# A change to a kernel

A Trainium2 kernel in raw Bass. Each change is traced through the code before it is run; then its result is given, and at the end why.

## The inputs

From the reference program:

~~~python
D_MODEL = 1024
BATCH = 1
SEQ = 256
DEPTH = 2
GRID_W = 64
CTX_LEN = 256
N_EVEN = (DEPTH + 1) // 2
N_ODD = DEPTH // 2
DN_ALPHA = (2 * DEPTH) ** 0.25
DN_BETA = (8 * DEPTH) ** -0.25
LN_EPS = 1e-6
D_FF = 2816
HY_W = D_MODEL // 2
HY_ORDER = 2
HY_IN = (HY_ORDER + 1) * HY_W
HY_EMB = 33
HY_FO = 64
HY_TARGET = 1e-2
HY_FAST = 0.3
HY_SLOW = 1.5
RW_W = D_MODEL - HY_W
RW_N = 64
RW_H = RW_W // RW_N
RW_DECAY_LORA = 64
RW_A_LORA = 64
RW_GATE_LORA = 128
RW_GN_EPS = 64e-5
RW_IN = 3 * RW_W + 2 * RW_DECAY_LORA + 2 * RW_A_LORA + RW_GATE_LORA
EV_IN = HY_IN + RW_IN
GLA_H = 4
GLA_DK = D_MODEL // 2
GLA_DV = D_MODEL
GLA_HK = GLA_DK // GLA_H
GLA_HV = GLA_DV // GLA_H
GLA_GATE_LORA = 16
GLA_NORMALIZER = 16.0
GLA_CHUNK = 64
GLA_EPS = 1e-5
OD_IN = 2 * GLA_DK + 2 * GLA_DV + 2 * GLA_GATE_LORA
kernel_name = "hyena_rwkv7_gla_prefix_trunk"
~~~

The reference program's inputs, by name, type and shape:

~~~text
x: float32 [1, 256, 1024]
c: float32 [1, 1024]
ctx: float32 [1, 256, 1024]
c_ctx: float32 [1024]
ada_w: float32 [2, 1024, 9216]
ada_b: float32 [2, 9216]
ln_g: float32 [2, 3, 1024]
ln_b: float32 [2, 3, 1024]
ffn_wg: float32 [2, 2, 1024, 2816]
ffn_wu: float32 [2, 2, 1024, 2816]
ffn_wd: float32 [2, 2, 2816, 1024]
ev_w_in: float32 [1, 1024, 3456]
ev_w_out: float32 [1, 1024, 1024]
hy_conv_w: float32 [1, 3, 1536]
hy_conv_b: float32 [1, 1536]
hy_f_w1: float32 [1, 33, 64]
hy_f_b1: float32 [1, 64]
hy_f_freq1: float32 [1, 64]
hy_f_w2: float32 [1, 64, 64]
hy_f_b2: float32 [1, 64]
hy_f_freq2: float32 [1, 64]
hy_f_w3: float32 [1, 64, 2048]
hy_skip: float32 [1, 2, 512]
rw_mu: float32 [1, 1920]
rw_w0: float32 [1, 2, 512]
rw_w_up: float32 [1, 2, 64, 512]
rw_a0: float32 [1, 2, 512]
rw_a_up: float32 [1, 2, 64, 512]
rw_g_up: float32 [1, 128, 512]
rw_k_k: float32 [1, 512]
rw_k_a: float32 [1, 512]
rw_r_k: float32 [1, 8, 64]
rw_gn_g: float32 [1, 512]
rw_gn_b: float32 [1, 512]
od_w_in: float32 [1, 1024, 3104]
od_w_out: float32 [1, 1024, 1024]
gla_g_up: float32 [1, 2, 16, 512]
gla_g_b: float32 [1, 2, 512]
gla_norm_g: float32 [1, 256]
~~~

## The kernel

This version passes the check below. Parts that the changes do not touch are left out, as marked.

~~~python
import math
from contextlib import ExitStack
import numpy as np
import concourse.bass as bass
from concourse import mybir
F32 = mybir.dt.float32
F32R = mybir.dt.float32r
U8 = mybir.dt.uint8
ALU = mybir.AluOpType
ACT = mybir.ActivationFunctionType
P = 128
D = 1024
KT = D // P
SEG = 256
NT = 2 * SEG
DEPTH = 2
F = 2816
FT = F // P
GRID_W = 64
ROWS = SEG // GRID_W
ALPHA = (2 * DEPTH) ** 0.25
LN_EPS = 1e-6
HW = 512
CT = HW // P
ZT = 27
HY_EMB, HY_FO = 33, 64
GN_EPS = 64e-5
GLA_EPS = 1e-5
GLA_N = 16.0
HK, HV = 128, 256
DECAY = math.exp(-0.5)
R = 2
PIECE = 1024
PIECES = 4
EVEN_PIECES = [4] * 6 + [3]
ODD_PIECES = [4, 1, 4, 4, 4, 4, 4]
FA = 12
SLOT = 4096
SUBS = 3 * DEPTH
Z_RING = 6
ARENA = 45568
LEVELS = 7
AC = 384
AN = 3 * D // AC
ADA_IN = {0: (1, 2), 2: (3, 4), 3: (5, None)}
ADA_AFTER = ((2, 3, 4, 5, 6, 7, 8, 9), (1, 2, 3, 4, 5, 6, 7, 8))
ADA_START = (40448, 0, 3072, 6144, 9216, 12288, 18688, 21760)
PAR = {}
def _columns():
    at = 0
# ... lines 51 to 53 left out
    at = P
# ... lines 55 to 57 left out
    at = 2 * P
# ... lines 59 to 63 left out
M_UP, M_LO, M_STRICT, M_GLA = 0, LEVELS, 2 * LEVELS, 2 * LEVELS + 4
def constants():
    i = np.arange(P)
    row, col = i[:, None], i[None, :]
# ... lines 68 to 73 left out
    same = row // 64 == col // 64
# ... lines 75 to 103 left out
NMASK = 2 * LEVELS + 6
def _round_bits(x, bits):
    e = math.floor(math.log2(abs(x)))
    s = 2.0 ** (bits - 1 - e)
    return math.floor(x * s) / s
TWO_PI = 2 * math.pi
PI_A = _round_bits(TWO_PI, 10)
PI_B = _round_bits(TWO_PI - PI_A, 11)
PI_C = TWO_PI - PI_A - PI_B
MAGIC = 1.5 * 2.0 ** 23
# ... lines 114 to 134 left out
def program(nc, A, K, out):
    chunks, piece0, arrival, holder = plan()
    with ExitStack() as ctx:
        def sb(name, n, dt=F32, parts=P):
            return ctx.enter_context(nc.sbuf_tensor(name, [parts, n], dt))
# ... lines 140 to 157 left out
        def rounded(name, at, n):
            return nc.alloc_sbuf_tensor_at(name, [P, n], F32R, offset=base + 4 * at)
# ... lines 160 to 167 left out
        psum = ctx.enter_context(nc.psum_tensor("psum", [P, 8, 512], F32))
# ... lines 169 to 178 left out
        bank = [psum[:, b, :] for b in range(8)]
# ... lines 180 to 183 left out
        def S(name):
            if name not in sems:
                sems[name] = ctx.enter_context(nc.semaphore(name))
            return sems[name]
        def col(name, i=0):
            return par[:, PAR[name] + i:PAR[name] + i + 1]
        def slot(n):
            return arena[:, (n % R) * SLOT:(n % R + 1) * SLOT]
        def split_hi(q):
            return w_hi[:, (q % PIECES) * PIECE:(q % PIECES + 1) * PIECE]
        def split_lo(q):
            return w_lo[:, (q % PIECES) * PIECE:(q % PIECES + 1) * PIECE]
        SPAN = 2 * (AN - 1) + 32
        scp = rs[:, 0:KT * SPAN]
        def ada_buf(g, c):
            at = 36864 if g else ADA_START[c]
            return arena[:, at:at + KT * AC].rearrange("p (k n) -> p k n", k=KT)
        def ada_rows(g):
            at = 36864 + KT * AC if g else 24832
            return arena[:, at:at + AC]
        def ada_bank(g):
            return bank[4 if g else 2]
        class Count:
            n = 0
            def step(self):
                self.n += 1
                return 1
# ... lines 211 to 248 left out
        state = arena[:, 42496:43008].rearrange("p (d c v) -> p d c v", d=2, c=CT)
        gate, kk = arena[:, 43008:45056], arena[:, 16384:18432]
        ar = arena[:, 0:4096].rearrange("p (d c e a t) -> p d c e a t", d=2, c=CT, e=2, a=2)
        bk = arena[:, 18432:20480].rearrange("p (d c a t) -> p d c a t", d=2, c=CT, a=2)
        bkt = arena[:, 4096:6144].rearrange("p (d a c) -> p d a c", d=2, a=2)
        nm = arena[:, 6144:10240].rearrange("p (d h a t) -> p d h a t", d=2, h=4, a=4)
        tu = arena[:, 10240:12288].rearrange("p (d a h t) -> p d a h t", d=2, a=2, h=4)
        zs = arena[:, 12288:13312].rearrange("p (d h t) -> p d h t", d=2, h=4)
        xs = arena[:, 13312:14336].rearrange("p (d a h v) -> p d a h v", d=2, a=2, h=4)
        vt = arena[:, 14336:16384].rearrange("p (b c) -> p b c", b=4)
        decays = [[arena[:, 38912 + 512 * i:39424 + 512 * i].rearrange("p (c t) -> p c t", c=CT) for i in range(3)],
                  [at.rearrange("p (c t) -> p c t", c=CT) for at in (tmp[:, 0:512], tmp[:, 512:1024],
# ... lines 261 to 263 left out
        def blocks(ap, m, which):
            lead = " ".join("abc"[:len(ap.shape) - 2])
            return ap.rearrange(f"p {lead} (g s m) -> p {lead} g s m", s=2, m=m)[(slice(None),) * (len(ap.shape)) + (which,)]
        def packed(ap, m):
            return ap.rearrange("p (g m) -> p g m", m=m)
# ... lines 269 to 290 left out
        def piece_at(phase, g, q):
            if phase == "odd_in" and q >= 4:
                return chunks[phase, g][1 + (q - 1) // 4 if q > 4 else 1], (q - 5) % 4 if q > 4 else 0
            return chunks[phase, g][q // 4], q % 4
        def piece_src(phase, g, q):
            n, at = piece_at(phase, g, q)
            s_ = slot(n)
            if phase.startswith("up"):
                return s_.rearrange("p (a k f) -> p a k f", a=2, k=KT)[:, at % 2, :, (at // 2) * P:(at // 2 + 1) * P]
            if phase.startswith("down"):
                return s_[:, at * D:(at + 1) * D]
            if phase == "odd_in" and q == 4:
                return s_[:, 0:KT * P].rearrange("p (k n) -> p k n", k=KT)
            cols = 384 if phase == "even_in" and q >= 24 else 512
            v_ = s_[:, 0:KT * cols].rearrange("p (k n) -> p k n", k=KT)
            if phase == "odd_in" and 9 <= q < 17:
                return v_[:, (at % 2) * 4:(at % 2 + 1) * 4, (at // 2) * 256:(at // 2 + 1) * 256]
            return v_[:, :, at * P:(at + 1) * P]
        def piece_shape(buf, src):
            if len(src.shape) == 2:
                return buf
            return buf.rearrange("p (k n) -> p k n", k=src.shape[1])
        def chunk_of(d, j):
            return j if d == 0 else j ^ 1
        def n_bank(d, cc, q):
            return (2, 3, 4, 5)[2 * cc + q] if d == 0 else (0, 1, 6, 7)[2 * cc + q]
        XCHUNK = lambda d, n: n if d == 0 else 3 - n
        def segments(g):
            return (0, 1) if g < 4 else (1,)
        U_BASE = [KT * (g + (g > 1) + (g > 4)) for g in range(SUBS)]
        FFN = (0, 2, 3, 5)
        LAST = 4
        def tile_at(g, p):
            return (KT - 1 - p, KT - 1 - p) if g in FFN else (p, (3 - p) % KT)
        def stat_banks(g):
            return [bank[tile_at(g, p)[1]] for p in range(3)]
        stat_sum = arena[:, 39936:40448]
        def when_freed():
            at, downs = [], 0
            for g in range(SUBS):
                if g in FFN:
                    f = FFN.index(g)
                    for t0, t1 in ((0, FA), (FA, FT)):
                        at += [(name, FT * f + t + 1) for t in range(t0, t1) for name in ("gate_mm", "gu_ready")]
                        n = t1 - t0
                        last = LAST if t0 else 1
                        at += [("split_used", downs + i + 1) for i in range(n - last)]
# ... lines 338 to 351 left out
        def _(sp):
            def free(n):
                if holder[n]:
                    sp.wait_ge(S("chunk_split"), holder[n])
            def load_ada(g, c):
                w = A["ada_w"][g // 3].rearrange("(k p) n -> p k n", p=P)
                if g and (g, c) != (1, 0):
                    sp.wait_ge(S("ada_used"), AN * g + c)
                at = 3 * D * (g % 3) + AC * c
                sp.dma_start(ada_buf(g, c), w[:, :, at:at + AC]).then_inc(S(f"ada_in{c}"), 16)
            def load_up(phase, g, c0, c):
                l, i = g // 3, (g % 3) // 2
                n = chunks[phase, g][c]
                dst = slot(n).rearrange("p (a k f) -> p a k f", a=2, k=KT)
                free(n)
                for a_, w in enumerate((A["ffn_wg"], A["ffn_wu"])):
                    sp.dma_start(dst[:, a_], w[l, i].rearrange("(k p) f -> p k f", p=P)
                                 [:, :, (c0 + c) * 256:(c0 + c + 1) * 256]).then_inc(S(f"slot{n % R}"), 16)
            def load_down(phase, g, k0, k1, c):
                wd = A["ffn_wd"][g // 3, (g % 3) // 2].rearrange("(k p) d -> p k d", p=P)
                n, k = chunks[phase, g][c], k0 + 4 * c
                m = min(4, k1 - k)
                free(n)
                sp.dma_start(slot(n)[:, 0:m * D].rearrange("p (k d) -> p k d", k=m),
                             wd[:, k:k + m, :]).then_inc(S(f"slot{n % R}"), 16)
            def load_cols(phase, g, w, blocks_, c0=0):
                v = w.rearrange("(k p) n -> p k n", p=P)
                for c, (at, m) in enumerate(blocks_, c0):
                    n = chunks[phase, g][c]
                    free(n)
                    sp.dma_start(slot(n)[:, 0:KT * m].rearrange("p (k n) -> p k n", k=KT),
                                 v[:, :, at:at + m]).then_inc(S(f"slot{n % R}"), 16)
# ... lines 384 to 427 left out
            EVEN = [(512 * c, min(512, ZT * P - 512 * c)) for c in range(7)]
            ODD = [(512, 512), (2048, 128), (0, 512), (1024, 512), (1536, 512), (2080, 512), (2592, 512)]
# ... lines 430 to 455 left out
        def _(act):
            def load(name, dst, src):
                act.dma_start(dst, src).then_inc(S(name), 16)
            load("ld_ident", ident[:, :], K["k_ident"])
            l0 = [("ada_b", 0, 72, A["ada_b"][0:1].rearrange("l (t p) -> (l t) p", p=P), 0),
# ... lines 461 to 504 left out
            def ada_out(g):
                act.wait_ge(S("ada_used"), AN * (g + 1))
                act.activation(ada_rows(g), ada_bank(g)[:, 0:AC], ACT.Copy).then_inc(S("ada_row"), 1)
            def hi(phase, g, q):
                n, pc, src = piece_at(phase, g, q)[0], piece0[phase, g] + q, piece_src(phase, g, q)
                act.wait_ge(S(f"slot{n % R}"), arrival[n])
                if pc >= PIECES:
                    act.wait_ge(S(freed[pc - PIECES][0]), freed[pc - PIECES][1])
                else:
                    act.wait_ge(S("ada_used"), 6)
                act.activation(piece_shape(split_hi(pc), src), src, ACT.Copy).then_inc(S("hi_done"), 1)
            def first_pieces(g, from_, to):
                phase = "even_in" if g == 1 else "odd_in" if g == 4 else "up_a"
                for q in range(from_, to):
                    hi(phase, g, q)
            def filter_out(o):
                act.wait_ge(S("filt_dft"), o + 1)
                for i, b in ((0, 0), (1, 1), (2, 3), (3, 4), (4, 0)):
                    act.activation(kf[:, o, i], bank[b], ACT.Copy).then_inc(S("kf_done"), 1)
                act.wait_ge(S("kf_done"), 6 * o + 5)
                act.activation(kf[0:1, o, 4], bank[5][0:1], ACT.Copy).then_inc(S("kf_done"), 1)
# ... lines 526 to 546 left out
            def h_affine(g):
                T0 = 0 if g < 4 else SEG
                for k in range(KT):
                    act.wait_ge(S("normed"), KT * g + k + 1)
                    act.activation(hv[:, k, T0:NT], hv[:, k, T0:NT], ACT.Identity, scale=col("ln_g", 8 * g + k),
                                   bias=col("ln_b", 8 * g + k)).then_inc(S("h_ready"), 1)
            def ffn_silu(g):
                f = FFN.index(g)
                TN = NT if g < 5 else SEG
                def silu(t):
                    jf = t % 2
                    act.wait_ge(S("gu_ready"), FT * f + t + 1)
                    if FT * f + t >= 2:
                        act.wait_ge(S("hid"), FT * f + t - 1)
                    act.activation(tmp[:, jf * NT:jf * NT + TN], bank[2 * jf][:, 0:TN], ACT.Silu)\
                       .then_inc(S("silu"), 1)
# ... lines 563 to 595 left out
            def out_hi(g, src, k, TN):
                act.activation(uhv[:, k, 0:TN], src[:, 0:TN], ACT.Copy).then_inc(S("u_hi"), 1)
            def even_mixer():
# ... lines 599 to 601 left out
                def turned(n):
                    if n == 0:
                        act.wait_ge(S("chunk_split"), chunks["even_in", 1][5] + 1)
                    act.wait_ge(S("hy_turned"), n + 1)
                    act.activation((vtok, x1tok)[n % 2][:, n // 2], bank[Z_RING + n % 2], ACT.Copy).then_inc(S("vtok"), 1)
# ... lines 607 to 640 left out
                for b in range(4):
                    act.wait_ge(S("v_turned"), b + 1)
                    act.activation(vt[:, b], bank[4 + b], ACT.Copy).then_inc(S("vt"), 1)
                def decays_of(j):
                    for d in range(2):
# ... lines 646 to 666 left out
                for j in range(4):
                    for hf in range(2):
# ... lines 669 to 671 left out
                        for lv in range(1, LEVELS):
                            m = 1 << lv
                            for d in range(2):
                                act.wait_ge(S("z_mm"), 2 * (LEVELS * gi + lv) + d + 1)
                                act.activation(blocks(zs[:, d].rearrange("p h t -> p (h t)"), m, d),
                                               blocks(bank[d], m, d), ACT.Copy).then_inc(S("zs"), 1)
                            if hf == 0 and lv in (2, 4):
                                d = lv // 2 - 1
                                for q in range(2):
                                    act.wait_ge(S("bk_turned"), 4 * j + 2 * d + q + 1)
                                    act.activation(bkt[:, d, q], bank[6 + q], ACT.Copy).then_inc(S("bkt"), 1)
                        for d in range(2):
                            act.wait_ge(S("x_mm"), 2 * gi + d + 1)
                            for q in range(2):
                                dst = xs[:, d, 0].rearrange("p (c q) v -> p q c v", q=2)[:, q]
                                ins = act.activation(dst, bank[2 * d + q][:, 0:128].rearrange("p (c v) -> p c v", c=2),
                                                     ACT.Copy)
                            ins.then_inc(S("xs"), 1)
                act.wait_ge(S("state_new"), 16)
                for k in range(CT):
# ... lines 692 to 795 left out
        def _(pe):
            def mm(dst, w, x, first_, last):
                return pe.matmul(dst, w, x, start=first_, stop=last, skip_group_check=True)
            pe.wait_ge(S("ld_ident"), 16)
# ... lines 800 to 804 left out
            for k in range(KT):
# ... lines 806 to 810 left out
                ins.then_inc(S("tok_turned"), 1)
            def mm3(dst, wh, wl, xh, xl, first_, last):
                mm(dst, wh, xh, first_, False)
                mm(dst, wh, xl, False, False)
                return mm(dst, wl, xh, False, last)
# ... lines 816 to 831 left out
            def ada_turn(g):
                pe.wait_ge(S("ada_row"), g + 1)
                for t in range(AC // P):
                    at = AC + 2 * AN * t
                    ins = mm(ada_bank(g)[:, at:at + 2 * AN], ada_rows(g)[:, t * P:(t + 1) * P], sel[:, :], True, True)
                ins.then_inc(S("ada_turned"), 1)
            def ada(g, c):
                pe.wait_ge(S(f"ada_in{c}"), 16 * (g + 1))
                w = ada_buf(g, c)
                for k in range(KT):
                    at, lo = 32 * (k % 4), SPAN * k + 2 * (AN - 1 - c)
                    ins = mm(ada_bank(g)[at:at + 32, 0:AC], scp[:, lo:lo + 32], w[:, k],
                             c == 0 and k < 4, c == AN - 1 and k >= 4)
                ins.then_inc(S("ada_used"), 1)
            def taps_of(o):
                pe.wait_ge(S("taps_free"), o + 1)
                for dr in range(2):
                    for a in range(2):
                        ins = mm(bank[4 + 2 * dr + a], h2[:, a * P:(a + 1) * P],
                                 w3[:, (2 * o + dr) * HW:(2 * o + dr + 1) * HW], True, True)
                ins.then_inc(S("filt_taps"), 1)
            def response_of(o):
                pe.wait_ge(S("taps"), o + 1)
                if o:
                    pe.wait_ge(S("kf_done"), 6 * o)
                for a in range(2):
                    st, en = a == 0, a == 1
                    mm(bank[0], dft[:, a, 0:P], taps[:, 0, a], st, en)
                    mm(bank[1], dft[:, a, P:2 * P], taps[:, 0, a], st, en)
                    mm(bank[3], sin0[:, a], tap_m[:, a], st, en)
                    mm(bank[4], dft[:, a, 3 * P:4 * P], tap_m[:, a], st, en)
                    ins = mm(bank[5][0:1], dft[:, a, 2 * P:2 * P + 1], taps[:, 0, a], st, en)
                ins.then_inc(S("filt_dft"), 1)
            pe.wait_ge(S("h_ready"), KT)
            pe.wait_ge(S("ld_filt"), 16 * 12)
            mm(bank[6][0:HY_FO, 0:SEG], fw1, zT, True, True).then_inc(S("filt_mm"), 1)
            pe.wait_ge(S("sc_ready"), 1)
            ada(0, 0)
            ada(0, 1)
            pe.wait_ge(S("sin_done"), 1)
            mm(bank[7][0:HY_FO, 0:SEG], fw2, h1, True, True).then_inc(S("filt_mm"), 1)
            ada(0, 2)
            ada(0, 3)
# ... lines 875 to 947 left out
            def first_mean(g):
                T0, TN = (0, NT) if g < 4 else (SEG, SEG)
                pe.wait_ge(S("resid"), KT * g + 1)
                mm(stat_banks(g)[0][:, 0:TN], mean_w[:, :], hv[:, tile_at(g, 0)[0], T0:NT], True, True)\
                    .then_inc(S("first_mean"), 1)
            def norm(g):
                TN = NT if g < 4 else SEG
                pe.wait_ge(S("summed"), (KT - 1) * (g + 1))
                mm(stat_banks(g)[1][:, 0:TN], mean_w[:, :], stat_sum[:, 0:TN], True, True).then_inc(S("mean"), 1)
                pe.wait_ge(S("sq_summed"), (KT - 1) * (g + 1))
                mm(stat_banks(g)[2][:, 0:TN], mean_w[:, :], rs[:, 0:TN], True, True).then_inc(S("mean_sq"), 1)
            def project_out(g, phase, TN):
                for i in range(KT):
# ... lines 961 to 972 left out
            def even_mixer():
# ... lines 974 to 1020 left out
                for q in range(20):
                    if q >= 8:
                        pe.wait_ge(S("lora_out"), q - 7)
                    d, c = q // 4, q % 4
                    lo = 64 * (d % 2)
                    if q < 16:
                        w = (w_up if q < 8 else a_up)[lo:lo + 64, c * P:(c + 1) * P]
                        x = bigt[lo:lo + 64, 24 if q < 8 else 25]
                    else:
                        w, x = g_up[:, c * P:(c + 1) * P], bigt[:, 26]
                    mm(bank[q % 8], w, x, True, True).then_inc(S("lora_psum"), 1)
                pe.wait_ge(S("lora_out"), 20)
                pe.wait_ge(S("kk_sq"), 1)
                for i in range(4):
                    mm(bank[i], blk[:, :], prep[:, i * NT:(i + 1) * NT], True, True).then_inc(S("kk_sum"), 1)
                for b in range(4):
                    for c in range(CT):
                        ins = pe.transpose(bank[4 + b][:, c * P:(c + 1) * P], zv[:, c * NT + b * P:c * NT + (b + 1) * P],
                                           ident[:, :])
                    ins.then_inc(S("v_turned"), 1)
                pe.wait_ge(S("bonus_in"), 1)
                pe.wait_ge(S("kk_norm"), 4)
                for i in range(4):
                    mm(bank[i], blk[:, :], bonus[:, i * NT:(i + 1) * NT], True, True).then_inc(S("bonus_sum"), 1)
                pe.wait_ge(S("vt"), 4)
                pe.wait_ge(S("prepared"), 1)
                pe.wait_ge(S("zeroed"), 1)
                for j in range(4):
                    for hf in range(2):
                        gi = 2 * j + hf
                        for d in range(2):
                            if hf == 0:
                                pe.wait_ge(S("slots"), 2 * j + d + 1)
                                pe.wait_ge(S("slots_r"), 2 * j + d + 1)
                            if d and gi:
                                pe.wait_ge(S("o_add"), 4 * gi)
                                pe.wait_ge(S("state_new"), 2 * gi)
                            for cc in range(2):
                                for q in range(2):
                                    mm(bank[n_bank(d, cc, q)], bk[:, d, 2 * hf + cc, q],
                                       ar[:, d, 2 * hf + cc].rearrange("p e a t -> p (e a t)"), True, True)\
                                        .then_inc(S("n_mm"), 1)
                        for lv in range(LEVELS):
                            m = 1 << lv
                            for d in range(2):
                                if lv == 0:
                                    pe.wait_ge(S("n_done"), 8 * gi + 8)
                                else:
                                    pe.wait_ge(S("tu"), (2 * (gi * LEVELS + lv - 1) + d + 1) * 2)
                                for hh in range(4):
                                    ins = mm(bank[d][:, hh * P:(hh + 1) * P], nm[:, d, hh, 0],
                                             ident[:, :] if lv == 0 else tu[:, d, 0, hh], True, True)
                                ins.then_inc(S("z_mm"), 1)
                            if lv == 0:
                                continue
                            for d in range(2):
                                pe.wait_ge(S("zs"), 2 * (gi * (LEVELS - 1) + lv - 1) + d + 1)
                                if lv < LEVELS - 1:
                                    for hh in range(4):
                                        mm(bank[2 + d][:, hh * P:(hh + 1) * P], tu[:, d, 1, hh], zs[:, d, hh], True, True)
                                for hh in range(4):
                                    ins = mm(bank[4 + d][:, hh * P:(hh + 1) * P], zs[:, d, hh], tu[:, d, 1, hh], True, True)
                                ins.then_inc(S("d_mm"), 1)
                            if hf == 0 and lv in (1, 3):
                                d = lv // 2
                                if d:
                                    pe.wait_ge(S("bkt"), 4 * j + 2)
                                for q in range(2):
                                    for c in range(CT):
                                        ins = pe.transpose(bank[6 + q][:, c * P:(c + 1) * P], bk[:, d, c, q],
                                                           ident[:, :])
                                    ins.then_inc(S("bk_turned"), 1)
                        vcol = lambda hh: (4 * hf + hh) * 64
                        for d in range(2):
                            pe.wait_ge(S("tu"), 2 * LEVELS * 2 * (gi + 1))
                            ch = chunk_of(d, j)
                            if hf == 0 and d == 0:
                                pe.wait_ge(S("state_in"), 2 * (j + 1))
                            for hh in range(4):
                                c = 2 * hf + hh // 2
                                dst = bank[2 * d + hh % 2][:, (hh // 2) * 64:(hh // 2 + 1) * 64]
                                mm(dst, ar[:, d, c, hh % 2, 0], state[:, d, c], True, False)
                                ins = mm(dst, nm[:, d, hh, 2], vt[:, ch, vcol(hh):vcol(hh) + 64], False, True)
                            ins.then_inc(S("x_mm"), 1)
                        for d in range(2):
                            pe.wait_ge(S("xs"), 2 * gi + d + 1)
                            for hh in range(4):
                                ins = mm(bank[4 + d][:, hh * 64:(hh + 1) * 64], tu[:, d, 1, hh], xs[:, d, 0, hh],
                                         True, True)
                            ins.then_inc(S("sa_mm"), 1)
                        pe.wait_ge(S("bkt"), 4 * (j + 1))
                        for d in range(2):
                            pe.wait_ge(S("sa"), 2 * gi + d + 1)
                            ch = chunk_of(d, j)
                            for hh in range(4):
                                c, lo = 2 * hf + hh // 2, 64 * (hh % 2)
                                v = vt[:, ch, vcol(hh):vcol(hh) + 64]
                                dst = bank[6 + hh % 2][lo:lo + 64, (2 * d + hh // 2) * P:(2 * d + hh // 2 + 1) * P]
                                mm(dst, xs[:, d, 1, hh], nm[:, d, hh, 1], True, False)
                                mm(dst, v, nm[:, d, hh, 3], False, False)
                                mm(dst, state[:, d, c], ar[:, d, c, hh % 2, 1], False, True)
                                dst = bank[d][lo:lo + 64, (hh // 2) * 64:(hh // 2 + 1) * 64]
                                mm(dst, bkt[:, d, 0, vcol(hh):vcol(hh) + 64], xs[:, d, 1, hh], True, False)
                                ins = mm(dst, bkt[:, d, 1, vcol(hh):vcol(hh) + 64], v, False, True)
                            ins.then_inc(S("os_mm"), 1)
                pe.wait_ge(S("o_add"), 32)
                pe.wait_ge(S("state_new"), 16)
                for i in range(4):
                    mm(bank[i], blk[:, :], oacc[:, i * NT:(i + 1) * NT], True, True).then_inc(S("gn_mean"), 1)
                for i in range(4):
                    pe.wait_ge(S("gn_sq"), i + 1)
                    mm(bank[4 + i], blk[:, :], gn_sq[:, i * NT:(i + 1) * NT], True, True).then_inc(S("gn_var"), 1)
                project_out(1, "even_out", NT)
            def odd_mixer():
                first_pair(4, "odd_in", bank[0:2], slice(0, NT), ("z1_psum", "z1_psum"))
                for i, (q, kind, j) in enumerate(OD_TILES):
                    if i < 2:
                        continue
                    pc = piece0["odd_in", 4] + q
                    pe.wait_ge(S("lo_done"), pc + 1)
                    if i >= 8:
                        pe.wait_ge(S("z1_done"), i - 7)
                    views = [(split_hi(pc + n), split_lo(pc + n)) for n in range(2 if kind == "v" else 1)]
                    kn = KT // len(views)
                    views = [tuple(w.rearrange("p (k n) -> p k n", k=kn) for w in pair) for pair in views]
                    for k in range(KT):
# ... lines 1147 to 1150 left out
                        if kind == "v":
                            tok = slice((j % 4) * P, (j % 4 + 1) * P)
                            ins = mm3(bank[i % 8][:, 0:SEG], uhv[:, k, tok], ulv[:, k, tok], wh, wl, st, en)
                        elif kind in ("k", "gd"):
# ... lines 1155 to 1160 left out
                for q in range(8):
                    mm(bank[q], gup[:, q // 4, (q % 4) * P:(q % 4 + 1) * P], ggd, True, True)\
                        .then_inc(S("lg_psum"), 1)
                pe.wait_ge(S("kout"), 1)
# ... lines 1165 to 1239 left out
        def _(ve):
# ... lines 1241 to 1267 left out
            def pad_silu():
                sc2 = scp.rearrange("p (k m) -> p k m", m=SPAN)
                ve.memset(scp, 0.0).then_inc(S("ve_steps"), v.step())
                ve.wait_ge(S("ve_steps"), v.n)
                ve.tensor_copy(sc2[:, :, 2 * AN - 1], sgc[:, 0:8]).then_inc(S("ve_steps"), v.step())
                ve.tensor_copy(sc2[:, :, 2 * AN - 2], sgc[:, 8:16]).then_inc(S("ve_steps"), v.step())
                ve.wait_ge(S("ve_steps"), v.n)
                ve.sem_inc(S("sc_ready"), 1)
# ... lines 1276 to 1332 left out
            def u_low(g, k):
                T0 = 0 if g < 5 else SEG
                ve.wait_ge(S("u_hi"), U_BASE[g] + k + 1)
                ve.tensor_tensor(ulv[:, k, T0:NT], uv[:, k, T0:NT], uhf[:, k, T0:NT], ALU.subtract).then_inc(S("u_lo"), 1)
            def out_lo(g, src, k, TN):
                ve.wait_ge(S("u_hi"), U_BASE[g] + KT + k + 1)
                ve.tensor_tensor(ulv[:, k, 0:TN], src[:, 0:TN], uhf[:, k, 0:TN], ALU.subtract).then_inc(S("u_lo"), 1)
            def ffn_gate(g):
                f = FFN.index(g)
                TN = NT if g < 5 else SEG
# ... lines 1343 to 1370 left out
            def norm(g):
# ... lines 1372 to 1374 left out
                def resid(p):
                    k, b = tile_at(g, p)
                    ve.wait_ge(S("y_done"), KT * g + p + 1)
                    for s in segments(g):
                        lo = s * SEG if g < 4 else 0
                        ins = ve.scalar_tensor_tensor(out=hs[:, k, s], in0=bank[b][:, lo:lo + SEG],
                                                      scalar=modv[:, 24 * (g % 3) + 16 + k, s:s + 1], in1=hs[:, k, s],
                                                      op0=ALU.mult, op1=ALU.add)
                    ins.then_inc(S("resid"), 1)
                def shifted(p):
                    ve.wait_ge(S("resid"), KT * g + p + 1)
                    ve.wait_ge(S("first_out"), g + 1)
                    if p == 2:
                        ve.wait_ge(S("sq"), (KT + 1) * g + 1)
                    if p >= 3:
                        ve.wait_ge(S("sq_summed"), (KT - 1) * g + p - 2)
                    ve.scalar_tensor_tensor(out=pair[p % 2], in0=first_, scalar=-8.0, in1=hv[:, tile_at(g, p)[0], T0:NT],
                                            op0=ALU.mult, op1=ALU.add).then_inc(S("shifted"), 1)
                def add_square(p):
                    ve.wait_ge(S("sq"), (KT + 1) * g + p + 1)
                    if p > 1:
                        ve.wait_ge(S("sq_summed"), (KT - 1) * g + p - 1)
                    ve.tensor_tensor(rs[:, 0:TN], rs[:, 0:TN], pair[p % 2], ALU.add).then_inc(S("sq_summed"), 1)
# ... lines 1398 to 1423 left out
                def centre(k):
                    ve.tensor_tensor(uv[:, k, T0:NT], hv[:, k, T0:NT], mean, ALU.subtract).then_inc(S("centred"), 1)
# ... lines 1426 to 1428 left out
                for k in range(KT):
# ... lines 1430 to 1432 left out
                    if g == 2:
                        turn = lambda ap: ap.rearrange("p (r c) -> p r c", r=ROWS)
                        ve.tensor_tensor(hs[:, k, 0], us[:, k, 0], rs[:, 0:SEG], ALU.mult)
                        ve.tensor_tensor(hs[:, k, 1].rearrange("p (c r) -> p r c", r=ROWS), turn(us[:, k, 1]),
                                         turn(rs[:, SEG:NT]), ALU.mult).then_inc(S("normed"), 1)
                    else:
                        ve.tensor_tensor(hv[:, k, T0:NT], uv[:, k, T0:NT], rs[:, 0:TN], ALU.mult).then_inc(S("normed"), 1)
# ... lines 1440 to 1444 left out
            def even_mixer():
# ... lines 1446 to 1512 left out
                ve.sem_inc(S("sums"), 1)
# ... lines 1514 to 1518 left out
                for d in range(2):
                    for c in range(CT):
                        dst = tile_of(kd[0] if d == 0 else kd1_factor, c)
                        ve.tensor_scalar(dst, tile_of(aa[d], c), col("k_a", c), small[:, 20 + c:21 + c],
                                         ALU.mult, ALU.add).then_inc(S("ve_steps"), v.step())
                ve.wait_ge(S("ve_steps"), v.n)
# ... lines 1525 to 1543 left out
                ve.sem_inc(S("prepared"), 1)
                chunk = lambda ap, ch: three(ap)[:, :, ch * P:(ch + 1) * P]
                def slots_of(j, d):
                    ch = chunk_of(d, j)
                    ve.wait_ge(S("exped"), 2 * j + d + 1)
                    recv, read, key = decays[d]
                    for e in range(2):
                        hp = slice(64 * e, 64 * e + 64)
                        ve.scalar_tensor_tensor(out=ar[hp, d, :, e, 0], in0=chunk(kk, ch)[hp], scalar=-1.0,
                                                in1=recv[hp], op0=ALU.mult, op1=ALU.mult)\
                            .then_inc(S("ve_steps"), v.step())
                    ve.tensor_tensor(bk[:, d, :, 1], chunk(kd[d], ch), key, ALU.mult).then_inc(S("ve_steps"), v.step())
                    ve.tensor_tensor(bk[:, d, :, 0], chunk(aa[d], ch), key, ALU.mult).then_inc(S("ve_steps"), v.step())
                    ve.wait_ge(S("ve_steps"), v.n)
                    ve.sem_inc(S("slots"), 1)
                def scale_state(j, d):
                    ed = edec[:, d, :, chunk_of(d, j)].unsqueeze(2).to_broadcast([P, CT, 64])
                    ve.tensor_tensor(state[:, d], state[:, d], ed, ALU.mult).then_inc(S("state_in"), 1)
                ve.wait_ge(S("edec"), 1)
                for d in range(2):
                    slots_of(0, d)
                    scale_state(0, d)
                ve.wait_ge(S("zeroed"), 1)
                for j in range(4):
                    for hf in range(2):
                        gi = 2 * j + hf
                        for d in range(2):
                            mk = maskv[:, M_STRICT + 2 * d:M_STRICT + 2 * d + 2].rearrange("p m t -> p (m t)")\
                                .unsqueeze(1).to_broadcast([P, 2, 2 * P])
                            for cc in range(2):
                                for q in range(2):
                                    ve.wait_ge(S("n_mm"), 8 * gi + 4 * d + 2 * cc + q + 1)
                                    ve.copy_predicated(nm[:, d, 2 * cc:2 * cc + 2, 2 * q:2 * q + 2]
                                                       .rearrange("p h a t -> p h (a t)"), mk,
                                                       bank[n_bank(d, cc, q)].rearrange("p (b t) -> p b t", b=2))\
                                        .then_inc(S("n_done"), 1)
                        for lv in range(LEVELS):
                            m = 1 << lv
                            for d in range(2):
                                um, tm = (M_UP, M_LO) if d == 0 else (M_LO, M_UP)
                                mask = lambda k, which: blocks(maskv[:, k + lv], m, which).unsqueeze(1)\
                                    .to_broadcast([P, 4, 64 // m, m])
                                wide = lambda ap, which: blocks(ap.rearrange("p (h t) -> p h t", h=4), m, which)
                                if lv == 0:
                                    ve.wait_ge(S("z_mm"), 2 * LEVELS * gi + d + 1)
                                    ve.wait_ge(S("tu_reset"), 2 * gi + d + 1)
                                    if d == 0:
                                        ve.wait_ge(S("n_done"), 8 * (gi + 1))
                                    tsrc = wide(bank[d], d)
                                    usrc = blocks(nm[:, d, :, 0], m, 1 - d)
                                else:
                                    ve.wait_ge(S("d_mm"), 2 * (gi * (LEVELS - 1) + lv - 1) + d + 1)
                                    tsrc = wide(bank[2 + d], d)
                                    usrc = wide(bank[4 + d], 1 - d)
                                if lv < LEVELS - 1:
                                    ve.copy_predicated(blocks(tu[:, d, 0], m, d), mask(tm, d), tsrc)\
                                        .then_inc(S("tu"), 1)
                                    ve.copy_predicated(blocks(tu[:, d, 1], m, 1 - d), mask(um, 1 - d), usrc)\
                                        .then_inc(S("tu"), 1)
                                else:
                                    ve.copy_predicated(blocks(tu[:, d, 1], m, 1 - d), mask(um, 1 - d), usrc)\
                                        .then_inc(S("tu"), 2)
                        if hf == 0:
                            ve.wait_ge(S("state_in"), 2 * (j + 1))
                        for d in range(2):
                            ve.wait_ge(S("sa_mm"), 2 * gi + d + 1)
                            ve.tensor_copy(xs[:, d, 1].rearrange("p h v -> p (h v)"), bank[4 + d][:, 0:256])\
                                .then_inc(S("sa"), 1)
                        ve.wait_ge(S("os_mm"), 2 * gi + 2)
                        for d in range(2):
                            st = state[:, d, 2 * hf:2 * hf + 2]
                            ve.tensor_tensor(st, st, bank[d][:, 0:128].rearrange("p (c v) -> p c v", c=2), ALU.add)\
                                .then_inc(S("ve_steps"), v.step())
                        ve.wait_ge(S("ve_steps"), v.n)
                        for d in range(2):
                            st = state[:, d, 2 * hf:2 * hf + 2]
                            ed = edec[:, d, 2 * hf:2 * hf + 2, chunk_of(d, j)].unsqueeze(2).to_broadcast([P, 2, 64])
                            ve.tensor_tensor(st, st, ed, ALU.mult).then_inc(S("state_new"), 1)
                        if hf and j < 3:
                            slots_of(j + 1, 0)
                        for d in range(2):
                            ch = chunk_of(d, j)
                            for q in range(2):
                                lo = 64 * q
                                dst = three(oacc)[lo:lo + 64, 2 * hf:2 * hf + 2, ch * P:(ch + 1) * P]
                                src = bank[6 + q][lo:lo + 64, 2 * d * P:2 * (d + 1) * P]\
                                    .rearrange("p (c t) -> p c t", c=2)
                                if j % 2 == 0:
                                    ve.tensor_copy(dst, src).then_inc(S("o_add"), 1)
                                else:
                                    ve.tensor_tensor(dst, dst, src, ALU.add).then_inc(S("o_add"), 1)
                        if hf and j < 3:
                            slots_of(j + 1, 1)
# ... lines 1637 to 1772 left out
        def _(pool):
            def remainder(phase, g, q):
                pc, src = piece0[phase, g] + q, piece_src(phase, g, q)
                pool.wait_ge(S("hi_done"), pc + 1)
                pool.tensor_tensor(piece_shape(split_lo(pc), src), src, piece_shape(split_hi(pc).bitcast(F32), src),
                                   ALU.subtract).then_inc(S("lo_done"), 1)
                return pc
            def remainders(phase, g, sizes, q=0):
                for count in sizes:
                    for _ in range(count):
                        pc = remainder(phase, g, q)
                        q += 1
                    pool.wait_ge(S("lo_done"), pc + 1)
                    pool.sem_inc(S("chunk_split"), 1)
            def first_phase(g):
                return "even_in" if g == 1 else "odd_in" if g == 4 else "up_a"
# ... lines 1789 to 1801 left out
            def recurrence_resets():
# ... lines 1803 to 1830 left out
                for gi in range(8):
                    j = gi // 2
                    if gi % 2 == 0:
                        for d in range(2):
# ... lines 1835 to 1838 left out
                            for e in range(2):
# ... lines 1840 to 1844 left out
                                pool.tensor_tensor(ar[hp, d, :, e, 1], three(zr)[hp, :, ch * P:(ch + 1) * P],
                                                   decays[d][1][hp], ALU.mult).then_inc(S("readers"), 1)
                            pool.wait_ge(S("readers"), 4 * j + 2 * d + 2)
                            pool.sem_inc(S("slots_r"), 1)
                    if gi:
                        pool.wait_ge(S("sa_mm"), 2 * gi)
                    for d in range(2):
                        pool.tensor_copy(tu[:, d].rearrange("p a h t -> p (a h) t"),
# ... lines 1853 to 1875 left out
OD_TILES = ([(j, "k", j) for j in range(4)] + [(4, "gd", 0)] + [(5 + j, "q", j) for j in range(4)]
            + [(9 + 2 * (j // 4), "v", j) for j in range(16)] + [(17 + j, "og", j) for j in range(8)])
OD_PIECES = 25
def kernel(**inputs):
# ... lines 1880 to 1883 left out
    for name, value in inputs.items():
        arr = np.ascontiguousarray(value)
        arrays["in_" + name] = arr
        A[name] = nc.dram_tensor("in_" + name, arr.shape, mybir.dt.from_np(arr.dtype), kind="ExternalInput").ap()
    for name, arr in constants().items():
        arrays[name] = arr
        K[name] = nc.dram_tensor(name, arr.shape, mybir.dt.from_np(arr.dtype), kind="ExternalInput").ap()
    out = nc.dram_tensor("out", (1, SEG, D), F32, kind="ExternalOutput").ap()
# ... lines 1892 to 1895 left out
~~~

## The check

Each version is built for the chip and then run in the instruction-level simulator with its race detector on. The run must end, and the outputs must be finite and agree with the reference within bounds. A version can fail by a data race, a semaphore race, a deadlock, NaN or inf, wrong values, a read of memory that it has not written, or a refusal by the build. The simulator fills memory that was never written with NaN and refuses most reads of bytes that still belong to an earlier tile. The race detector takes semaphore waits and drains, with what follows from them, as order. Queue order serves between TensorE's matmuls and transposes, except in the row-tile case below; on another engine it does not order a compute instruction's write after an earlier compute instruction's read, whatever the distance. It also counts as data races, when nothing orders them, two engines on one PSUM bank and 32-partition quadrant, reads included; two matmuls from different row tiles of one tiling mode into one bank and quadrant; and two Pool instructions in which different Q7 cores both read or both write the same 16 partitions, the cores being counted from each operand's start partition. A wait on an engine's compute instruction covers its earlier compute instructions. Most reads of SBUF or PSUM bytes last written under another tensor's name are refused, padding included.

## Change 1, to the kernel above

~~~diff
--- before.py
+++ after.py
@@ -312,8 +312,8 @@
             return buf.rearrange("p (k n) -> p k n", k=src.shape[1])
         def chunk_of(d, j):
             return j if d == 0 else j ^ 1
-        def n_bank(d, cc, q):
-            return (2, 3, 4, 5)[2 * cc + q] if d == 0 else (0, 1, 6, 7)[2 * cc + q]
+        def n_bank(d, cc, e):
+            return (2, 3, 4, 5)[2 * cc + e] if d == 0 else (0, 1, 6, 7)[2 * cc + e]
         XCHUNK = lambda d, n: n if d == 0 else 3 - n
         def segments(g):
             return (0, 1) if g < 4 else (1,)
@@ -1057,9 +1057,13 @@
                                 pe.wait_ge(S("state_new"), 2 * gi)
                             for cc in range(2):
                                 for q in range(2):
-                                    mm(bank[n_bank(d, cc, q)], bk[:, d, 2 * hf + cc, q],
-                                       ar[:, d, 2 * hf + cc].rearrange("p e a t -> p (e a t)"), True, True)\
-                                        .then_inc(S("n_mm"), 1)
+                                    for e in range(2):
+                                        hp = slice(64 * e, 64 * e + 64)
+                                        ins = mm(bank[n_bank(d, cc, e)][:, 2 * P * q:2 * P * (q + 1)],
+                                                 bk[hp, d, 2 * hf + cc, q],
+                                                 ar[hp, d, 2 * hf + cc, e].rearrange("p a t -> p (a t)"), True, True)
+                                        if q:
+                                            ins.then_inc(S("n_mm"), 1)
                         for lv in range(LEVELS):
                             m = 1 << lv
                             for d in range(2):
@@ -1112,16 +1116,22 @@
                         for d in range(2):
                             pe.wait_ge(S("sa"), 2 * gi + d + 1)
                             ch = chunk_of(d, j)
-                            for hh in range(4):
-                                c, lo = 2 * hf + hh // 2, 64 * (hh % 2)
-                                v = vt[:, ch, vcol(hh):vcol(hh) + 64]
-                                dst = bank[6 + hh % 2][lo:lo + 64, (2 * d + hh // 2) * P:(2 * d + hh // 2 + 1) * P]
-                                mm(dst, xs[:, d, 1, hh], nm[:, d, hh, 1], True, False)
-                                mm(dst, v, nm[:, d, hh, 3], False, False)
-                                mm(dst, state[:, d, c], ar[:, d, c, hh % 2, 1], False, True)
-                                dst = bank[d][lo:lo + 64, (hh // 2) * 64:(hh // 2 + 1) * 64]
-                                mm(dst, bkt[:, d, 0, vcol(hh):vcol(hh) + 64], xs[:, d, 1, hh], True, False)
-                                ins = mm(dst, bkt[:, d, 1, vcol(hh):vcol(hh) + 64], v, False, True)
+                            for cc in range(2):
+                                c = 2 * hf + cc
+                                heads = [(2 * cc + e, slice(64 * e, 64 * e + 64), bank[6 + e]) for e in range(2)]
+                                v = [vt[:, ch, vcol(hh):vcol(hh) + 64] for hh, _, _ in heads]
+                                out = [b[hp, (2 * d + cc) * P:(2 * d + cc + 1) * P] for _, hp, b in heads]
+                                new = [bank[d][hp, cc * 64:(cc + 1) * 64] for _, hp, _ in heads]
+                                for hh, _, _ in heads:
+                                    mm(out[hh % 2], xs[:, d, 1, hh], nm[:, d, hh, 1], True, False)
+                                for hh, _, _ in heads:
+                                    mm(out[hh % 2], v[hh % 2], nm[:, d, hh, 3], False, False)
+                                for hh, _, _ in heads:
+                                    mm(out[hh % 2], state[:, d, c], ar[:, d, c, hh % 2, 1], False, True)
+                                for hh, _, _ in heads:
+                                    mm(new[hh % 2], bkt[:, d, 0, vcol(hh):vcol(hh) + 64], xs[:, d, 1, hh], True, False)
+                                for hh, _, _ in heads:
+                                    ins = mm(new[hh % 2], bkt[:, d, 1, vcol(hh):vcol(hh) + 64], v[hh % 2], False, True)
                             ins.then_inc(S("os_mm"), 1)
                 pe.wait_ge(S("o_add"), 32)
                 pe.wait_ge(S("state_new"), 16)
@@ -1571,11 +1581,10 @@
                             mk = maskv[:, M_STRICT + 2 * d:M_STRICT + 2 * d + 2].rearrange("p m t -> p (m t)")\
                                 .unsqueeze(1).to_broadcast([P, 2, 2 * P])
                             for cc in range(2):
-                                for q in range(2):
-                                    ve.wait_ge(S("n_mm"), 8 * gi + 4 * d + 2 * cc + q + 1)
-                                    ve.copy_predicated(nm[:, d, 2 * cc:2 * cc + 2, 2 * q:2 * q + 2]
-                                                       .rearrange("p h a t -> p h (a t)"), mk,
-                                                       bank[n_bank(d, cc, q)].rearrange("p (b t) -> p b t", b=2))\
+                                ve.wait_ge(S("n_mm"), 8 * gi + 4 * d + 2 * cc + 2)
+                                for e in range(2):
+                                    ve.copy_predicated(nm[:, d, 2 * cc + e].rearrange("p (q a) t -> p q (a t)", q=2), mk,
+                                                       bank[n_bank(d, cc, e)].rearrange("p (q t) -> p q t", q=2))\
                                         .then_inc(S("n_done"), 1)
                         for lv in range(LEVELS):
                             m = 1 << lv
~~~

### Trace

1. The hunks.
- Hunk 1: `n_bank(d, cc, e)` picks the bank by head half e instead of q; the lists (2,3,4,5) and (0,1,6,7) stay.
- Hunk 2, TensorE: one K=128, N=512 matmul per (cc, q) becomes two K=64, N=256 matmuls. Operands are `bk[hp, d, c, q]` and `ar[hp, d, c, e]`, the output is `bank[n_bank(d, cc, e)][:, 256q:256(q+1)]`, and `n_mm` rises only at q = 1.
- Hunk 3, TensorE: the `os_mm` groups of heads 2cc and 2cc+1 are interleaved, into `bank[6 + e][hp]` and `bank[d][hp]`.
- Hunk 4, VectorE: one wait `n_mm >= 8gi+4d+2cc+2` per cc, then two `copy_predicated` into `nm[:, d, 2cc+e]`, each adding 1 to `n_done`.

2. Values in hunk 2. In `ar`, `slots_of` writes data only to `ar[hp, d, :, e, 0]` and Pool only to `ar[hp, d, :, e, 1]`. If hp is the same half in both, only half e of slot e carries data. Pool's definition of hp and the zeroing behind `zeroed` are in lines left out. The old contraction over 128 partitions then equals the new one over hp, since the other half added zeros. Shapes: lhsT [64, 128], rhs [64, 256], output [128, 256] fp32, within one bank. Both operands start at partition 64e, which gives row tile 0 or 64. The new reads are a subset of the old ones, under the same names and behind the same `slots`, `slots_r` waits.

3. Layout in hunk 4. Before, bank (cc, q) held (e, a, t) and went to `nm[h = 2cc+e, a' = 2q+a]`. Now bank (cc, e) holds (q, a, t), and `"p (q a) t -> p q (a t)"` puts it at a' = 2q+a of head 2cc+e. `mk` is [P, 2, 256], broadcast over its middle axis, which is now q; the mask depends on (a, t) only. Each element lands where it did before.

4. Two `start=True` matmuls in one bank. q = 0 fills columns 0 to 255 and q = 1 fills 256 to 511. The Trainium skill, PSUM — Partial Sum Buffer, states that a first matmul clears bits, not data, over the bank and the quadrants it writes. The q = 0 group is a single finished matmul, so its data survives, and all 512 columns are written before the read.

5. Counts. Per (gi, d): 2 cc × 2 e = 4 increments of `n_mm`, 8 per gi as before. At gi = 0, d = 0 the waits are 2 and 4, at d = 1 they are 6 and 8. At gi = 3 they are 26, 28, 30, 32. At gi = 7 the last is 56+4+2+2 = 64, the total. Value 2cc+2 comes from the (q=1, e=1) matmul, the last of that cc, and it covers the three before it. `n_done` still gives 8 per gi, matching `n_done >= 8 * gi + 8`. While VectorE reads banks 2 and 3, TensorE writes 4 and 5, then 0, 1, 6, 7; no bank is shared.

6. Row tiles within one trip. Can e = 0 and e = 1 meet in one bank? For d = 0, cc = 0 the order is bank 2 (row 0), bank 3 (row 64), bank 2, bank 3. Every bank keeps one row tile: even list positions take row 0 and odd ones row 64, so banks 2, 4, 0, 6 are row 0 and banks 3, 5, 1, 7 are row 64. The mapping does not depend on gi, so repeats across trips use the same tile.

7. Row tiles against earlier K=64 matmuls. The lora loop writes `bank[q % 8]` with K=64 and M=128: q = 0..3 and 8..11 use row 0 into banks 0..3, and q = 4..7 and 12..15 use row 64 into banks 4..7. This is the same tiling mode, and bank 1 (row 0 there, row 64 now) crosses tiles. Is it ordered? `pe.wait_ge(S("lora_out"), 20)` stands after that loop, and `lora_out` answers the `lora_psum` increments; its incrementing lines are left out. The printed `pe.wait_ge(S("vt"), 4)` also orders it: `vt` follows `v_turned`, incremented by TensorE transposes issued after the lora matmuls, and a wait on an engine's compute instruction covers its earlier compute instructions. That closes it.

8. Row-64 matmuls against full-array neighbours. At gi > 0, d = 0 the new matmuls write banks 2 to 5 with no wait of their own, after the `os_mm` matmuls into banks 0, 1, 6, 7. Earlier writers of banks 2 to 5 are `x_mm`, `sa_mm` and `d_mm`. `pe.wait_ge(S("sa"), 2 * gi + d + 1)` in the previous trip follows `sa_mm`, which covers them, and covers VectorE's reads of banks 4 and 5. ScalarE's reads are covered by the `xs` waits. For d = 1, `o_add >= 4gi` and `state_new >= 2gi` follow `os_mm >= 2gi`, so banks 0, 1, 6, 7 are clear. Afterwards the `z_mm` matmuls wait for `n_done >= 8gi+8`, which follows the last `n_mm`. At gi = 0 the `bonus_sum` matmuls into banks 0 to 3 precede without a printed chain; the Trainium skill, TensorE: Matmul & The Clock Gate, states that matmuls start and end in program order, and these are K=128, another tiling mode than the rule names. Their readers come before the increment of `prepared`, in lines left out and unchanged.

9. Hunk 3, the `out` groups. `out[0]` is bank 6, partitions 0 to 63; `out[1]` is bank 7, partitions 64 to 127. Different banks, so neither start clears the other. Columns for d = 1, cc = 1: (2+1)·128 = 384 to 512, equal to the old `(2 * d + hh // 2) * P`. `hh % 2` equals e. Group cc = 1 starts in bank 6 only after group cc = 0 has issued its third matmul.

10. Hunk 3, the `new` groups. Both are in `bank[d]` and are now open together: start e=0, start e=1, add e=0, add e=1. Does the second start wipe the first group's bits? By the same PSUM page the cleared region is the bank on the quadrants written, and groups in different quadrants of one bank are independent. M = 64, so e = 0 writes quadrants 0 and 1 and e = 1 writes 2 and 3. The e = 0 bits stay set and the add accumulates. All these matmuls contract over 128 partitions, so they differ in column tile only; the row-tile rule does not apply. `skip_group_check=True` is passed by `mm`. `os_mm` still rises once per d on the last matmul.

11. Weighing. No fault follows from the printed lines: counts, layouts and banks match, and no space is added. The riskiest new accesses are the interleaved `new` groups in `bank[d]`, closed by `bank[d][hp, ...]` placing them in disjoint quadrants, and the row-64 matmuls, closed by `n_bank(d, cc, e)` giving each row tile its own bank. A race report between a row-64 matmul and the gi = 0 neighbours is the remaining possibility, ahead of wrong values. The version is expected to pass.

Verdict before the run: it passes the check (chance of passing: 80 in 100).

### Result

The version passed the check. It also gave the right result on a Trainium2 chip.

## Why change 1 passed

A near version failed with a data race:

~~~text
PsumBankConflict: PSUM bank conflict (core 0): PE WRITE(psum) and the earlier PE WRITE(psum) both use PSUM bank 3, partitions 0-31, and nothing orders them: the earlier instruction is PE instruction #2659 and engine PE is only synchronized with PE instructions through #2657. PSUM collision: two Tensor Engine matmuls from different row tiles (stationary operands at SBUF partitions 64 and 0, tiling mode 64x128) write the same PSUM bank quadrant (partitions 0-127 and 0-127) without ordering. The PE array runs different row tiles of one tiling mode concurrently; on trn2 this is NRT error 1004 (PSUM_COLLISION) at 4 or more fp32 columns per matmul and silently wrong sums at 1-2 columns.
[cut]
~~~

From that version to this one (the hunks that bear on the fault; one other is left out):

~~~diff
--- before.py
+++ after.py
@@ -313,6 +313,6 @@
         def chunk_of(d, j):
             return j if d == 0 else j ^ 1
-        def n_bank(d, cc, q):
-            return (2, 3, 4, 5)[2 * cc + q] if d == 0 else (0, 1, 6, 7)[2 * cc + q]
+        def n_bank(d, cc, e):
+            return (2, 3, 4, 5)[2 * cc + e] if d == 0 else (0, 1, 6, 7)[2 * cc + e]
         XCHUNK = lambda d, n: n if d == 0 else 3 - n
         def segments(g):
@@ -1057,11 +1057,12 @@
                                 pe.wait_ge(S("state_new"), 2 * gi)
                             for cc in range(2):
-                                for turn in range(2):
+                                for q in range(2):
                                     for e in range(2):
-                                        hp, q = slice(64 * e, 64 * e + 64), e ^ turn
-                                        ins = mm(bank[n_bank(d, cc, q)][:, 2 * P * e:2 * P * (e + 1)],
+                                        hp = slice(64 * e, 64 * e + 64)
+                                        ins = mm(bank[n_bank(d, cc, e)][:, 2 * P * q:2 * P * (q + 1)],
                                                  bk[hp, d, 2 * hf + cc, q],
                                                  ar[hp, d, 2 * hf + cc, e].rearrange("p a t -> p (a t)"), True, True)
-                                ins.then_inc(S("n_mm"), 2)
+                                        if q:
+                                            ins.then_inc(S("n_mm"), 1)
                         for lv in range(LEVELS):
                             m = 1 << lv
~~~

The weak spot is the split of each K=128 matmul into two K=64 matmuls, whose operands `bk[hp, ...]` and `ar[hp, ...]` start at partition 0 or 64, two row tiles. The rule, stated by the check and by the Trainium skill, PSUM — Partial Sum Buffer: matmuls from different row tiles of one tiling mode must not write one bank and quadrant unordered; queue order does not serve.

`bank[n_bank(d, cc, e)]` keeps it right. The bank follows e, so banks 2, 4, 0, 6 get only row 0 and banks 3, 5, 1, 7 only row 64.

The near version wrote `bank[n_bank(d, cc, q)]` with `q = e ^ turn`. For d = 0, cc = 0 it issues bank 2 (row 0), bank 3 (row 64), bank 3 (row 0), bank 2 (row 64), with no wait between. The message names bank 3, partitions 64 and 0, mode 64x128: the second and third of these, the only two matmuls of a trip of this loop that write bank 3. It calls this a real trn2 fault, error 1004; that version's chip run: not run. In the original kernel `n_bank(d, cc, q)` was safe because one matmul over 128 partitions wrote each bank.

The interleaved groups in `bank[d][hp, ...]` hold because they lie in different quadrants, which the same page calls independent.

The trace in hindsight. Step 6 decided it: each bank keeps one row tile, the very point on which the near version broke. Step 10 closed the second risk, the interleaved groups. One clause of step 8 is false: it says that at gi > 0, d = 0 the new matmuls have no wait of their own, but `if hf == 0:` puts the `slots` and `slots_r` waits before them at gi = 2, 4 and 6, so the clause holds only at odd gi. The order that the step derives from the `sa` and `xs` waits stands, and the other steps hold on recount. Step 2 rested on left-out lines for Pool's `hp` and the zeroing behind `zeroed`; steps 7 and 8 leaned on the left-out increments of `lora_out` and the left-out readers before the increment of `prepared`, step 7 with a printed chain through `vt` besides. The pass settles for the check the doubt of step 11 about the gi = 0 neighbours and the equality of values in step 2; the chip run also gave the right result.

To carry over. When a matmul over 128 partitions is split into K=64 halves starting at partitions 0 and 64, list the bank and row tile of each matmul in issue order, and check that no bank and quadrant gets both row tiles without a semaphore wait that covers the earlier one or an explicit drain between them.
